# A change to a kernel

A Trainium2 kernel in raw Bass. Each change is traced through the code before it is run; then its result is given, and at the end why.

## The inputs

From the reference program:

~~~python
D_MODEL = 1024
BATCH = 1
SEQ = 1024
DEPTH = 2
DEC_BATCH = 1
DEC_SEQ = 64
PAST_LEN = 256
CHUNK = 64
Q_BLOCK = 128
N_EVEN = (DEPTH + 1) // 2
N_ODD = DEPTH // 2
HEAD_DIM = 64
H_A = 4
DK_A = HEAD_DIM
DV_A = 2 * HEAD_DIM
H_B = 8
DK_B = HEAD_DIM
H_C = D_MODEL // HEAD_DIM
C_PAST_CHUNKS = 8
C_BAND_PAST = C_PAST_CHUNKS * CHUNK
REL_CLIP = 256
D_FF = 4 * D_MODEL
NORM_EPS = 1e-6
A_QK = H_A * 2 * DK_A
A_V = H_A * DV_A
B_QK = H_B * DK_B
D_IN_EVEN = 2 * A_QK + A_V + 3 * B_QK + H_B
D_MIX = A_V + B_QK
NEG_INF = -1e30
kernel_name = 'hybrid_streaming_encoder_step'
_drawn_inputs = setup_inputs
def setup_inputs(seed: int = 0) -> dict:
    key = jax.random.key(seed)
    ks = jax.random.split(key, 32)
    def nrm(k, shape, scale=1.0):
        return scale * jax.random.normal(k, shape, jnp.float32)
    w_c = min(C_BAND_PAST, PAST_LEN)
    return {
        'x_prompt': nrm(ks[0], (BATCH, SEQ, D_MODEL)),
        'x_sample': nrm(ks[1], (DEC_BATCH, DEC_SEQ, D_MODEL)),
        'cache_a_k': nrm(ks[2], (N_EVEN, DEC_BATCH, PAST_LEN, H_A, 2 * DK_A)),
        'cache_a_v': nrm(ks[3], (N_EVEN, DEC_BATCH, PAST_LEN, H_A, DV_A)),
        'cache_b_k': nrm(ks[4], (N_EVEN, DEC_BATCH, PAST_LEN, H_B, DK_B)),
        'cache_b_v': nrm(ks[5], (N_EVEN, DEC_BATCH, PAST_LEN, H_B, DK_B)),
        'cache_b_logf': jax.nn.log_sigmoid(2.0 + nrm(ks[6], (N_EVEN, DEC_BATCH, PAST_LEN, H_B), 0.5)),
        'cache_c_k': nrm(ks[7], (N_ODD, DEC_BATCH, w_c, H_C, HEAD_DIM)),
        'cache_c_v': nrm(ks[8], (N_ODD, DEC_BATCH, w_c, H_C, HEAD_DIM)),
        'w_in_even': nrm(ks[9], (N_EVEN, D_MODEL, D_IN_EVEN), D_MODEL ** -0.5),
        'b_forget': 2.0 + nrm(ks[10], (N_EVEN, H_B), 0.1),
        'lam_q1': nrm(ks[11], (N_EVEN, DK_A), 0.1),
        'lam_k1': nrm(ks[12], (N_EVEN, DK_A), 0.1),
        'lam_q2': nrm(ks[13], (N_EVEN, DK_A), 0.1),
        'lam_k2': nrm(ks[14], (N_EVEN, DK_A), 0.1),
        'subln_g': 1.0 + nrm(ks[15], (N_EVEN, DV_A), 0.05),
        'w_out_even': nrm(ks[16], (N_EVEN, D_MIX, D_MODEL), D_MIX ** -0.5),
        'w_in_odd': nrm(ks[17], (N_ODD, D_MODEL, 3 * D_MODEL), D_MODEL ** -0.5),
        'rel_bias': nrm(ks[18], (N_ODD, H_C, 2 * REL_CLIP + 1), 0.5),
        'w_out_odd': nrm(ks[19], (N_ODD, D_MODEL, D_MODEL), D_MODEL ** -0.5),
        'g_pre_mix': 1.0 + nrm(ks[20], (DEPTH, D_MODEL), 0.05),
        'g_post_mix': 1.0 + nrm(ks[21], (DEPTH, D_MODEL), 0.05),
        'g_pre_ffn': 1.0 + nrm(ks[22], (DEPTH, D_MODEL), 0.05),
        'g_post_ffn': 1.0 + nrm(ks[23], (DEPTH, D_MODEL), 0.05),
        'w_ffn_up': nrm(ks[24], (DEPTH, D_MODEL, D_FF), D_MODEL ** -0.5),
        'w_ffn_down': nrm(ks[25], (DEPTH, D_FF, D_MODEL), D_FF ** -0.5),
    }
def setup_inputs(seed=0):
    import zlib
    import numpy as np
    out = dict(_drawn_inputs(seed))
    spreads = {}
    factors = {}
    for name, (base, spread) in spreads.items():
        noise = np.random.default_rng([zlib.crc32(name.encode()), seed]).standard_normal(out[name].shape)
        drawn = base * np.exp(spread * noise) if base else spread * noise
        out[name] = __import__('jax').numpy.asarray(drawn.astype(out[name].dtype))
    for name, factor in factors.items():
        out[name] = (out[name] * factor).astype(out[name].dtype)
    return out
~~~

## The kernel

This version passes the check below. Parts that the changes do not touch are left out, as marked.

~~~python
import concourse.bass as bass
from concourse import mybir
from contextlib import ExitStack, contextmanager
P = 128
D_MODEL, D_FF = 1024, 4096
KT_D = D_MODEL // P
N_PROMPT, N_SAMPLE, N_CACHE = 1024, 64, 256
TOK = N_PROMPT + N_SAMPLE
CHUNKS = [(0, 384), (384, 384), (768, 320)]
GROUPS = 8
FF_GROUPS = 8
KCOLS = N_PROMPT + N_CACHE + N_SAMPLE
QCOLS = TOK + 64
C_BAND = 640
SAMPLE = 8
ORDER = [7, 6, 5, 4, 3, 2, 1, SAMPLE, 0]
S_AT = [24, 18, 12, 8, 4, 0, 0, 0, 0]
NEG = -1e30
EPS = 1e-6
# ... lines 20 to 30 left out
    first = SAMPLE if b == SAMPLE else k0 // P
# ... lines 32 to 34 left out
        self.what, self.block, self.m, self.tiles, self.engine = what, block, m, tiles, engine
# ... lines 36 to 58 left out
        u.bank = n % 2
        u.prev = flat[n - 2] if n >= 2 else None
    return slots, flat, count
USES = {k: bank_uses(k) for k in "ABC"}
class Section:
    def __init__(self, kind, layer, reps, per, units=0, att="", g0=0, proj=False, f=0, last=False, nxt=0):
        self.kind, self.layer, self.reps, self.per = kind, layer, reps, per
        self.units = units
        self.att, self.g0, self.proj = att, g0, proj
        self.f, self.last, self.nxt = f, last, nxt
        self.base, self.unit, self.loaded = {}, 0, 0
    def at(self, i, name, k=0):
        v = self.base.get(name, 0) + k
        return v if self.reps == 1 else i * self.per.get(name, 0) + v
# ... lines 73 to 76 left out
STAGE = [0, 1, 2, 0]
def stage_loads(units):
    return {f"ld{s}": 16 * sum(STAGE[u] == s for u in units) for s in range(3)}
def add(*counts):
# ... lines 81 to 86 left out
def make_sections():
# ... lines 88 to 102 left out
    for layer in (0, 1):
# ... lines 104 to 113 left out
        for f, reps in ((0, 1), (1, FF_GROUPS - 2), (FF_GROUPS - 1, 1)):
            last = f == FF_GROUPS - 1
# ... lines 116 to 119 left out
    for s in out:
# ... lines 121 to 123 left out
        base = add(base, {name: v * s.reps for name, v in s.per.items()})
# ... lines 125 to 127 left out
def section(kind, layer, last=False):
    return next(s for s in SECTIONS if s.kind == kind and s.layer == layer and (not last or s.last))
NORMS = {0: dict(pre=("pre_mix", 0)), 1: dict(post=("post_mix", 0), pre=("pre_ffn", 0)),
         2: dict(post=("post_ffn", 0), pre=("pre_mix", 1)), 3: dict(post=("post_mix", 1), pre=("pre_ffn", 1)),
         4: dict(post=("post_ffn", 1))}
JOBS = [(n, c, part) for n in range(5) for c in range(3) for part in ("post", "pre") if part in NORMS[n]]
GAINS = [(which, layer) for which in ("pre_mix", "post_mix", "pre_ffn", "post_ffn") for layer in (0, 1)]
# ... lines 135 to 142 stand in the diff
LAST_TICK = 4 * 2 + 6
# ... lines 144 to 149 stand in the diff
    f32, f32r, bf16 = mybir.dt.float32, mybir.dt.float32r, mybir.dt.bfloat16
    ALU, ACT, AX = mybir.AluOpType, mybir.ActivationFunctionType, mybir.AxisListType
    ctx = ExitStack()
    with ctx:
        spot = [-(-nc.sbuf_base // 32) * 32]
        def place(name, offset, shape, dt=f32, size=4):
            for n in shape[1:]:
                size *= n
            assert offset + size <= nc.sbuf_usable_end, (name, offset, size)
            return nc.alloc_sbuf_tensor_at(name, shape, dt, offset=offset), offset + -(-size // 32) * 32
        def own(name, shape, dt=f32, size=4):
            t, spot[0] = place(name, spot[0], shape, dt, size)
            return t
        XH, XL = own("XH", [P, 8 * TOK], f32r), own("XL", [P, 8 * TOK], f32r)
# ... lines 164 to 166 left out
        ident, ones = own("ident", [P, P]), own("ones", [P, P])
        identb, trib = own("identb", [P, P], bf16, 2), own("trib", [P, P], bf16, 2)
        G = own("G", [P, 8 * KT_D])
        subg, bF, nlam = own("subg", [P, 1]), own("bF", [8, 1]), own("nlam", [P, 1])
        halfpow = own("halfpow", [P, 3])
        ST, RS = own("ST", [P, 3]), own("RS", [P, 3])
# ... lines 173 to 175 left out
        r, xb = spot[0], 8 * TOK * 4
        XRES, _ = place("XRES", r, [P, 8 * TOK])
        U, _ = place("U", r, [P, 8 * TOK], f32r)
        ACC, z = place("ACC", r + xb, [P, 8 * TOK])
        QT, z1 = place("QT", z, [P, TOK])
        KT, z1 = place("KT", z1, [P, KCOLS])
# ... lines 182 to 190 stand in the diff
        Kh, a = place("Kh", a, [P, KCOLS], f32r)
        Kl, a = place("Kl", a, [P, KCOLS], f32r)
        V, a = place("V", a, [P, 11, P])
        BIAS, a = place("BIAS", a, [P, 2, KCOLS])
        f0 = a
        PR, a = place("PR", a, [P, 2, 2, N_PROMPT])
        PT, a = place("PT", a, [P, 2, 8, P])
        OT, a = place("OT", a, [P, TOK])
        ON, a = place("ON", a, [P, P])
        assert a <= z
        ZF, f1 = place("ZF", f0, [8, KCOLS])
        FA, f1 = place("FA", f1, [8, KCOLS])
        LF, f1 = place("LF", f1, [8, KCOLS])
        NC, f1 = place("NC", f1, [8, KCOLS])
# ... lines 205 to 210 left out
        x_scr = [nc.dram_tensor(f"x_scr{n}", (P, 8 * TOK), f32).ap() for n in range(3)]
# ... lines 212 to 215 left out
        ps = ctx.enter_context(nc.psum_tensor("ps", [P, 8, 512], f32))
        def semaphore(name):
            return ctx.enter_context(nc.semaphore("s_" + name))
        names = ("D evA evD "
# ... lines 220 to 223 left out
                 "ms rs on2 "
                 "ost os0 os1 ohi olo "
                 "uhi um uu").split()
# ... lines 227 to 233 stand in the diff
            if not isinstance(value, int) or value > 0:
                eng.wait_ge(sem[name], value)
        @contextmanager
# ... lines 237 to 242 left out
        def ct(buf, c, k, n=1):
            o, w = CHUNKS[c]
            return buf[:, 8 * o + k * w:8 * o + (k + n) * w]
# ... lines 246 to 251 stand in the diff
                wait(eng, name, nth_of(n, 2, "pre") + 1)
            for c in range(3):
                wait(eng, f"xst{c}", 16 * n)
            wait(eng, "fst", 48)
        def transposed(use, bank):
            rows = [P if use.what == "V" and t != SAMPLE + 2 else N_SAMPLE if use.what == "V" else t[1] for t in use.tiles]
            first = use.tiles[0] if use.what == "V" else use.tiles[0][0] // P
            buf = V[:, :, :] if use.what == "V" else PT[:, use.m, :, :]
            full = sum(n == P for n in rows)
            out = []
            if full:
                out.append((buf[:, first:first + full, :].rearrange("p t q -> p (t q)"), bank[:, 0:full * P]))
            if full < len(rows):
                last = use.tiles[-1] if use.what == "V" else first + full
                out.append((buf[0:N_SAMPLE, last, :], bank[0:N_SAMPLE, full * P:(full + 1) * P]))
            return out
        @block.sync
        def _(sp):
            def load_unit(sec, i, k, u, prev):
                n = sec.pick(i, sec.loaded + k, sec.per["wlo"])
                wait(sp, "wlo", sec.pick(i, sec.loaded + k - prev + 1, sec.per["wlo"]))
                sp.dma_start(WS[STAGE[u]][:, :], w_in[n, :, :]).then_inc(sem[f"ld{STAGE[u]}"], 16)
# ... lines 274 to 284 stand in the diff
            sp.wait_ge(sem["rel"], 3)
            sp.dma_start(rel_t.ap(), RB1[:, :]).then_inc(sem["rels"], 16)
            sp.wait_ge(sem["rels"], 16)
            sp.dma_start(toep_scr, bass.AP(rel_t, P - 1, [[768, 16], [-1, P], [1, C_BAND]])).then_inc(sem["toep"], 16)
            for sec in SECTIONS:
                if sec.kind == "T0":
                    wait(sp, "uu", sec.at(None, "uu"))
# ... lines 292 to 363 left out
        def _(pool):
            def lo_unit(sec, i, k, u):
                pool.wait_ge(sem["whi"], sec.pick(i, sec.loaded + k + 1, sec.per["wlo"]))
                pool.tensor_tensor(WL[u][:, :], WS[STAGE[u]][:, :], WH[u][:, :].bitcast(f32), ALU.subtract)\
                    .then_inc(sem["wlo"], 1)
            def norm(n, c, what):
                o, w = CHUNKS[c]
                cols = slice(8 * o, 8 * (o + w))
                if what == "post_load" and n in (2, 4):
                    pool.wait_ge(sem["D"], section("FF", n // 2 - 1, True).at(None, "D", 12 + 8 * (c + 1)))
                    pool.wait_ge(sem[f"xst{c}"], 16 * (n - 1))
                    pool.dma_start(ct(XRES, c, 0, 8), x_scr[n - 2][:, cols]).then_inc(sem[f"xl{c}"], 16)
                elif what in ("post_pow", "pre_pow"):
                    j = JOBS.index((n, c, what[:-4]))
                    pool.wait_ge(sem["st"], j + 1)
                    full = w // P
                    ins = pool.tensor_tensor(RS[:, 0:full], ST[:, 0:full], halfpow[:, 0:full], ALU.pow)
                    if w % P:
                        h = w % P
                        ins = pool.tensor_tensor(RS[0:h, full:full + 1], ST[0:h, full:full + 1], halfpow[0:h, 0:1], ALU.pow)
                    ins.then_inc(sem["pw"], 1)
                elif what == "post_x":
                    j = nth_of(n, c, "post")
                    pool.wait_ge(sem["xs"], j + 1)
                    pool.wait_ge(sem[f"xl{c}"], 16 * (n + 1))
                    pool.tensor_tensor(ct(XRES, c, 5, 3), ct(XRES, c, 5, 3), ct(ACC, c, 5, 3), ALU.add).then_inc(sem["xuP"], 1)
                    pool.wait_ge(sem["xuP"], j + 1)
                    pool.wait_ge(sem["xuD"], j + 1)
                    dst = y_out if n == 4 else x_scr[n - 1]
                    pool.dma_start(dst[:, cols], ct(XRES, c, 0, 8)).then_inc(sem[f"xst{c}"], 16)
                elif what == "pre_lo":
                    j = nth_of(n, c, "pre")
                    pool.wait_ge(sem["hh"], j + 1)
                    pool.tensor_tensor(ct(XL, c, 4, 4), ct(ACC, c, 4, 4), ct(XH, c, 4, 4).bitcast(f32), ALU.subtract)\
                        .then_inc(sem["hlP"], 1)
                    if n in (1, 3):
                        pool.wait_ge(sem["hlP"], j + 1)
                        pool.wait_ge(sem["hlD"], j + 1)
                        pool.memset(ct(ACC, c, 0, 8), 0.0).then_inc(sem["az"], 1)
# ... lines 403 to 421 stand in the diff
                        if s >= 6:
                            lo_unit(sec, None, s - 6, s - 6)
                        if sec.layer == 1:
                            norm_at(2, NORM_ON + s)
                elif sec.kind == "ATT":
                    if sec.g0 % GROUPS == 0:
                        norms_over(pool, sec)
                        pool.memset(Qh[:, TOK:QCOLS].bitcast(f32), 0.0).then_inc(sem["pad"], 1)
                        pool.memset(Ql[:, TOK:QCOLS].bitcast(f32), 0.0).then_inc(sem["pad"], 1)
                    with runs(pool, sec) as i:
# ... lines 432 to 443 left out
                        if not sec.proj:
                            lo_unit(sec, i, 0, 3)
                            for o in range(8):
                                pool.wait_ge(sem["ohi"], sec.at(i, "ohi", o + 1))
                                src = (QT, VT)[o % 2] if o < 7 else OT
                                for c, (t0, w) in enumerate(CHUNKS):
                                    ins = pool.tensor_tensor(ct(XL, c, o), src[:, t0:t0 + w], ct(XH, c, o).bitcast(f32), ALU.subtract)
                                ins.then_inc(sem["olo"], 1)
                elif sec.kind == "OUT":
                    n = 1 + 2 * sec.layer
                    pool.wait_ge(sem["D"], sec.at(None, "D", 1))
                    for c, (t0, w) in enumerate(CHUNKS):
                        if n == 3:
                            pool.wait_ge(sem[f"xst{c}"], 32)
# ... lines 458 to 463 stand in the diff
                else:
                    with runs(pool, sec) as i:
                        for t in range(12):
                            if t >= 8:
                                lo_unit(sec, i, t - 8, t - 8)
# ... lines 469 to 474 stand in the diff
                                norm_at(2 + 2 * sec.layer, t - 3)
                    if sec.last and sec.layer == 1:
                        for tick in range(NORM_ON, LAST_TICK + 1):
                            norm_at(4, tick)
        @block.scalar
        def _(act):
            def hi_unit(sec, i, k, u, uses, release):
                st = STAGE[u]
                act.wait_ge(sem[f"ld{st}"], sec.at(i, f"ld{st}", 16 * uses))
                wait(act, "D", release)
# ... lines 485 to 513 stand in the diff
                if u == 0:
                    act.activation(QT[:, t0:t0 + w], bank[:, 0:w], ACT.Copy, scale=0.125).then_inc(sem["evA"], 1)
                elif u == 1 and c < 2:
                    act.copy(KT[:, t0:t0 + w], bank[:, 0:w]).then_inc(sem["evA"], 1)
                elif u == 1:
                    act.copy(KT[:, t0:N_PROMPT], bank[:, 0:N_PROMPT - t0])
                    act.copy(KT[:, N_PROMPT + N_CACHE:], bank[:, N_PROMPT - t0:w]).then_inc(sem["evA"], 1)
                else:
                    act.copy(VT[:, t0:t0 + w], bank[:, 0:w]).then_inc(sem["evA"], 1)
            first = Section("START", 0, 1, {})
            act.nop().then_inc(sem["xA"], 1)
            for u in range(3):
# ... lines 526 to 534 stand in the diff
            act.copy(RB1[:, 0:383], RB0[:, 512:513].to_broadcast([16, 383])).then_inc(sem["rel"], 1)
            act.wait_ge(sem["const"], 96)
            act.wait_ge(sem["rels"], 16)
            for sec in SECTIONS:
                if sec.kind == "T0":
# ... lines 540 to 545 stand in the diff
                            norm_at(2, NORM_ON + s)
                    if sec.layer == 0:
                        for c, (t0, w) in enumerate(CHUNKS):
                            act.wait_ge(sem["D"], 10 + c)
                            act.activation(ZF[:, t0:t0 + w], ps[0:8, (9 + c) % 2, 0:w], ACT.Identity, bias=bF[:, 0:1])\
                                .then_inc(sem["evA"], 1)
# ... lines 552 to 554 left out
                        act.activation(FA[:, 0:TOK], FA[:, 0:TOK], ACT.Exp, scale=-1.0).then_inc(sem["fexp"], 1)
                        act.wait_ge(sem["fexp"], 1)
                        act.activation(FA[:, 0:TOK], FA[:, 0:TOK], ACT.Ln, bias=1.0).then_inc(sem["flog"], 1)
                elif sec.kind == "ATT":
# ... lines 559 to 562 left out
                    with runs(act, sec) as i:
                        def empty(use):
# ... lines 565 to 574 left out
                            for dst, src in transposed(use, bank):
                                ins = act.copy(dst, src)
# ... lines 577 to 594 left out
                        def output_hi(o):
# ... lines 596 to 600 left out
                            src = (QT, VT)[o % 2] if o < 7 else OT
                            for c, (t0, w) in enumerate(CHUNKS):
                                ins = act.copy(ct(XH, c, o), src[:, t0:t0 + w])
                            ins.then_inc(sem["ohi"], 1)
                        wait(act, "S", sec.at(i, "S"))
                        act.wait_ge(sem["evA"], sec.at(i, "evA"))
# ... lines 607 to 611 left out
                        for s in range(11):
# ... lines 613 to 629 left out
                            if sec.proj and s < 9:
                                empty_dense(s)
                                if s >= 6:
                                    hi_unit(sec, i, s - 6, s - 6, 1, sec.at(i, "D", s + 1))
                            if not sec.proj and 1 <= s < 8:
                                output_hi(s - 1)
                        if not sec.proj:
                            output_hi(7)
                elif sec.kind == "OUT":
                    for t in range(24):
                        q, c, u = t // 12, t % 12 // 4, t % 4
# ... lines 641 to 646 stand in the diff
                        norm_at(1 + 2 * sec.layer, t - 15)
                else:
                    with runs(act, sec) as i:
                        for t in range(12):
                            c, u = t // 4, t % 4
                            w = CHUNKS[c][1]
# ... lines 653 to 655 left out
                            act.activation(TU[:, t % 2, 0:w], ps[:, t % 6, 0:w], ACT.Relu).then_inc(sem["evA"], 1)
                            act.wait_ge(sem["evA"], sec.at(i, "evA", t + 1))
                            if sec.f == 0:
                                act.wait_ge(sem[f"xst{c}"], 16 * (1 + 2 * sec.layer))
                            act.activation(ct(U, c, u), TU[:, t % 2, 0:w], ACT.Square).then_inc(sem["uhi"], 1)
                            if c == 2:
                                hi_unit(sec, i, u, u, 2 if u == 3 else 1, sec.at(i, "D", t + 1))
# ... lines 663 to 669 stand in the diff
                            if sec.last:
                                norm_at(2 + 2 * sec.layer, t - 3)
                    if sec.last and sec.layer == 1:
                        for tick in range(NORM_ON, LAST_TICK + 1):
                            norm_at(4, tick)
        @block.vector
        def _(dve):
            def norm(n, c, what):
                part, step = what.split("_")
                w = CHUNKS[c][1]
# ... lines 680 to 698 stand in the diff
                    for q in range(full + (h > 0)):
                        v = P if q < full else h
                        ins = dve.tensor_scalar(DG[0:v, q * P:q * P + v], ident[0:v, 0:v], RS[0:v, q:q + 1], None, ALU.mult)
                    ins.then_inc(sem["dg"], 1)
                elif step in ("x", "h"):
                    src = ACC if step == "x" else XRES
                    dve.wait_ge(sem["rb"], j + 1)
                    if step == "h" and n:
                        dve.wait_ge(sem["xuP"], nth_of(n, c, "post") + 1)
# ... lines 708 to 714 stand in the diff
                        ins.then_inc(sem["xs"], 1)
                        dve.wait_ge(sem["xs"], nth_of(n, c, "post") + 1)
                        dve.wait_ge(sem[f"xl{c}"], 16 * (n + 1))
                        dve.tensor_tensor(ct(XRES, c, 0, 5), ct(XRES, c, 0, 5), ct(ACC, c, 0, 5), ALU.add).then_inc(sem["xuD"], 1)
                elif step == "lo":
                    dve.wait_ge(sem["hh"], nth_of(n, c, "pre") + 1)
                    dve.tensor_tensor(ct(XL, c, 0, 4), ct(ACC, c, 0, 4), ct(XH, c, 0, 4).bitcast(f32), ALU.subtract)\
                        .then_inc(sem["hlD"], 1)
            def norm_at(n, tick):
                for c, what in norm_pieces("dve", n, tick):
                    norm(n, c, what)
            for name in ("ttr", "xD"):
# ... lines 727 to 735 stand in the diff
                    for k in range(2):
                        dve.tensor_tensor_reduce(out=LQ[:, 2 * k, :], in0=LQ[:, 2 * k, :], in1=LQ[:, 2 * k + 1, :],
                                                 scale=1.0, scalar=0.0, op0=ALU.mult, op1=ALU.add,
                                                 accum_out=LP[:, k:k + 1]).then_inc(sem["lamdot"], 1)
                    dve.wait_ge(sem["evA"], 12)
                    dve.scalar_tensor_tensor(out=FA[:, 0:TOK], in0=ZF[:, 0:TOK], scalar=-1.0, in1=ZF[:, 0:TOK],
                                             op0=ALU.mult, op1=ALU.max).then_inc(sem["fabs"], 1)
# ... lines 743 to 746 left out
                    dve.tensor_scalar(nlam[:, :], nlam[:, :], -LAM_INIT, None, ALU.add).then_inc(sem["lam"], 1)
                    dve.wait_ge(sem["flog"], 1)
                    for t0, t1, to in ((0, N_PROMPT, 0), (N_PROMPT, TOK, N_PROMPT + N_CACHE)):
# ... lines 750 to 759 left out
                elif sec.kind == "ATT":
# ... lines 761 to 765 left out
                    with runs(dve, sec) as i:
# ... lines 767 to 769 left out
                            dve.wait_ge(sem["S"], sec.at(i, "S", 2 * s + m + 1))
# ... lines 771 to 777 left out
                        def set_free(s):
                            if s < 2:
                                wait(dve, "xpe", sec.at(i, "xpe"))
                            else:
                                last = [use for use in USES[kind][1] if use.what == "T" and use.block == ORDER[s - 2]][-1]
                                dve.wait_ge(sem["xpe"], sec.at(i, "xpe", last.n + 1))
                        def empty(use, s):
                            dve.wait_ge(sem["xpe"], sec.at(i, "xpe", use.n + 1))
                            bank = ps[:, 6 + use.bank, :]
                            if use.what != "PV":
                                for dst, src in transposed(use, bank):
                                    ins = dve.tensor_copy(dst, src)
                                ins.then_inc(sem["xD"], 1)
# ... lines 791 to 793 left out
                            if kind != "A":
                                dve.tensor_scalar(ON[:, 0:64], bank[:, 0:64], RI[:, q:q + 1], None, ALU.mult)
                                dve.tensor_scalar(ON[:, 64:P], bank[:, 64:P], RI[:, q + 1:q + 2], None, ALU.mult).then_inc(sem["xD"], 1)
# ... lines 797 to 803 stand in the diff
                            dve.wait_ge(sem["ex"], sec.at(i, "ex", 2 * s + 2))
                            dve.reciprocal(RI[:, q:q + 2], L[:, q:q + 2]).then_inc(sem["ri"], 1)
                            if kind == "A":
                                dve.wait_ge(sem["ri"], sec.at(i, "ri", s + 1))
                                dve.scalar_tensor_tensor(out=CS[:, s % 2:s % 2 + 1], in0=L[:, q:q + 1], scalar=RI[:, q + 1:q + 2],
                                                         in1=nlam[:, 0:1], op0=ALU.mult, op1=ALU.mult).then_inc(sem["cs"], 1)
                                dve.wait_ge(sem["cs"], sec.at(i, "cs", s + 1))
                                dve.scalar_tensor_tensor(out=PR[:, s % 2, 0, 0:n], in0=PR[:, s % 2, 1, 0:n], scalar=CS[:, s % 2:s % 2 + 1],
                                                         in1=PR[:, s % 2, 0, 0:n], op0=ALU.mult, op1=ALU.add).then_inc(sem["comb"], 1)
                        def normed(k):
                            dve.wait_ge(sem["rs"], sec.at(i, "rs", k + 1))
                            dve.tensor_scalar(ON[:, :], ON[:, :], RSO[:, k % 2:k % 2 + 1], None, ALU.mult).then_inc(sem["on2"], 1)
# ... lines 816 to 820 left out
                        if kind == "C":
                            for m in range(2):
                                dve.memset(BIAS[0:64, m, C_BAND - 64:C_BAND], NEG)
                                ins = dve.memset(BIAS[64:P, m, 0:64], NEG)
# ... lines 825 to 850 left out
                elif sec.kind == "FF":
                    with runs(dve, sec) as i:
# ... lines 853 to 855 left out
                            dve.wait_ge(sem["evA"], sec.at(i, "evA", t + 1))
# ... lines 857 to 863 left out
                        for t in range(12):
                            c, u = t // 4, t % 4
                            w = CHUNKS[c][1]
                            for v in (2 * t, 2 * t + 1):
                                dve.wait_ge(sem["D"], sec.at(i, "D", 12 + v + 1))
                                if sec.f == 0:
                                    dve.wait_ge(sem["az"], 3 * sec.layer + c + 1)
                                else:
                                    dve.wait_ge(sem["evD"], sec.at(i, "evD", v + 1 - 24))
                                acc = ct(ACC, c, 2 * u + v % 2)
                                dve.tensor_tensor(acc, ps[:, v % 6, 0:w], acc, ALU.add).then_inc(sem["evD"], 1)
                            if sec.last:
                                norm_at(2 + 2 * sec.layer, t - 3)
                    if sec.last and sec.layer == 1:
                        for tick in range(NORM_ON, LAST_TICK + 1):
                            norm_at(4, tick)
        @block.tensor
        def _(pe):
            def norm(n, c, what):
# ... lines 883 to 902 stand in the diff
                    norm(n, c, what)
            def product(bank, w, c, slot, k, m, src, tiles, lo):
                t, p = m // 3, m % 3
                wt = (WH, WH, WL)[p][slot][:, (k + t) * P:(k + t + 1) * P]
                xt = ct((src, lo[0], src)[p], c, t + (0, lo[1], 0)[p])
                return pe.matmul(bank[:, 0:w], wt, xt, start=m == 0, stop=m == 3 * tiles - 1, skip_group_check=False)
            def step(bank, c, slot):
                for m in range(N_MM):
                    ins = product(bank, CHUNKS[c][1], c, slot, 0, m, XH, KT_D, (XL, 0))
                ins.then_inc(sem["D"], 1)
            def weights(sec, i, u):
                per = {"ATT": 3, "FF": 8}.get(sec.kind, 0)
                pe.wait_ge(sem["wlo"], sec.pick(i, sec.unit + u + 1, per))
            def h_ready(n, c):
                pe.wait_ge(sem["hlD"], nth_of(n, c, "pre") + 1)
                pe.wait_ge(sem["hlP"], nth_of(n, c, "pre") + 1)
# ... lines 919 to 927 stand in the diff
                        c, u = (s // 3, s % 3) if s < 9 else (s - 9, 3)
                        if s >= 2:
                            pe.wait_ge(sem["evA"], sec.at(None, "evA", s - 1))
                        else:
                            wait(pe, "evD", sec.at(None, "evD", s - 5))
                        if c == 0:
                            weights(sec, None, u)
                        if u == 0:
                            h_ready(2 * sec.layer, c)
# ... lines 937 to 942 stand in the diff
                        pe.wait_ge(sem["pad"], 2 * (sec.layer + 1))
                        pe.wait_ge(sem["hs"], nth_of(2 * sec.layer, 2, "pre") + 1)
                    with runs(pe, sec) as i:
                        def scores(s, m):
                            q0, k0, n, _ = block_of(kind, ORDER[s])
                            wait(pe, "ttr", sec.at(i, "ttr", 2 * (s - 1) + m + 1 if s else 0))
# ... lines 949 to 951 left out
                            for b, o in enumerate(range(0, n, 512)):
                                w = min(512, n - o)
                                out = ps[:, 2 + 2 * m + b, :]
# ... lines 955 to 960 left out
                                ins = pe.matmul(out[:, 0:w], Ql[rows, q], Kh[rows, k], start=False, stop=True)
                            ins.then_inc(sem["S"], 1)
                        def use_bank(use, s):
# ... lines 964 to 970 left out
                            if use.what == "V":
                                pe.wait_ge(sem["evA"], sec.at(i, "evA"))
                                for k, t in enumerate(use.tiles):
                                    t0, v = (t * P, P) if t < 8 else (N_PROMPT, N_SAMPLE)
                                    ins = pe.transpose(bank[0:v, k * P:(k + 1) * P], VT[:, t0:t0 + v], ident[:, :])
                            elif use.what == "T":
                                k, st = s - 1, (s - 1) % 2
# ... lines 978 to 981 left out
                                for n, (o, v, _) in enumerate(use.tiles):
                                    ins = pe.transpose(bank[0:v, n * P:(n + 1) * P], PR[:, st, use.m, o:o + v], ident[:, :])
                            elif use.what == "OT":
# ... lines 985 to 990 left out
                                ins = pe.transpose(bank[:, 0:P], ON[:, :], ident[:, :])
                            else:
# ... lines 993 to 998 left out
                                for m in range(1 if kind == "A" else 2):
                                    f = slice(0, P) if kind == "A" else slice(64 * m, 64 * m + 64)
                                    for n, (o, v, t) in enumerate(use.tiles):
                                        ins = pe.matmul(bank[:, f], PT[0:v, m, o // P, :], V[0:v, t, f],
                                                        start=n == 0, stop=n == len(use.tiles) - 1)
                            ins.then_inc(sem["xpe"], 1)
                        for s in range(11):
                            uses = USES[kind][0][s]
                            last = 23 if s and S_AT[min(s, 8)] < 12 else 10
# ... lines 1008 to 1013 left out
                                    pe.wait_ge(sem["evA"], sec.at(i, "evA"))
                                elif s >= 2:
                                    pe.wait_ge(sem["evA"], sec.at(i, "evA", s - 1))
                                if c == 0:
                                    weights(sec, i, u)
                            for m in range(N_MM + 1):
# ... lines 1020 to 1025 left out
                                if s < 9 and sec.proj and m < N_MM:
                                    ins = product(ps[:, s % 2, :], CHUNKS[c][1], c, u, 0, m, XH, KT_D, (XL, 0))
# ... lines 1028 to 1030 left out
                    pe.wait_ge(sem["evA"], sec.at(None, "evA"))
# ... lines 1032 to 1036 left out
                            pe.wait_ge(sem["evA"], sec.at(None, "evA", t - 5))
# ... lines 1038 to 1046 left out
                                pe.wait_ge(sem["evA"], sec.at(i, "evA", t - 5))
                            else:
                                pe.wait_ge(sem["evD"], sec.at(i, "evD", t - 5))
# ... lines 1050 to 1064 left out
                                    pe.wait_ge(sem["evA"], sec.at(i, "evA", 7 + v))
                                else:
                                    pe.wait_ge(sem["evD"], sec.at(i, "evD", v - 5))
# ... lines 1068 to 1121 left out
        bf_in=a["b_forget"][0].reshape(8, 1), lam_in=np.concatenate([a[n] for n in ("lam_q1", "lam_k1", "lam_q2", "lam_k2")]),
        kcache=kcache, vcache=vcache, logf_cache=a["cache_b_logf"][0, 0].T, alibi=alibi, rel_bias=a["rel_bias"][0],
        ident_in=np.eye(P, dtype=np.float32), identb_in=np.eye(P).astype(ml_dtypes.bfloat16), tri_in=causal)
# ... lines 1125 to 1150 left out
~~~

## The check

Each version is built for the chip and then run in the instruction-level simulator with its race detector on. The run must end, and the outputs must be finite and agree with the reference within bounds. A version can fail by a data race, a semaphore race, a deadlock, NaN or inf, wrong values, a read of memory that it has not written, or a refusal by the build. The simulator fills memory that was never written with NaN and refuses most reads of bytes that still belong to an earlier tile.

## Change 1, to the kernel above

~~~diff
--- before.py
+++ after.py
@@ -135,8 +135,8 @@
 def nth_of(n, c, part):
     return [j for j in JOBS if j[2] == part].index((n, c, part))
 PLAN = {
-    "act": [(0, "post_sq"), (3, "pre_sq"), (6, "pre_hi")],
-    "dve": [(0, "post_red"), (1, "post_diag"), (2, "post_x"), (3, "pre_red"), (4, "pre_diag"), (5, "pre_h"), (6, "pre_lo")],
+    "act": [(2, "pre_sq"), (5, "pre_hi")],
+    "dve": [(1, "post_diag"), (2, "post_x"), (3, "pre_red"), (4, "pre_diag"), (5, "pre_h"), (6, "pre_lo")],
     "pe": [(1, "post_stat"), (2, "post_bc"), (4, "pre_stat"), (5, "pre_bc")],
     "pool": [(0, "post_load"), (1, "post_pow"), (2, "post_x"), (4, "pre_pow"), (6, "pre_lo")],
 }
@@ -144,6 +144,11 @@
 def norm_pieces(engine, n, tick):
     return [(c, what) for c in range(3) for at, what in PLAN[engine]
             if 4 * c + at == tick and what.split("_")[0] in NORMS[n]]
+SQUARES = 3 * KT_D
+def square_of(n, t):
+    if n % 2:
+        return t % 12 // 4, t % 4 == 0 and t < 12
+    return t // KT_D, t % KT_D == 0
 NORM_ON = 9
 def build_program(nc, x_in, w_in, gains_in, subg_in, bf_in, lam_in, kcache, vcache, logf_cache, alibi, rel_bias,
                   ident_in, identb_in, tri_in, y_out, k_out, v_out, logf_out, vband_out):
@@ -182,9 +187,9 @@
         VT, z1 = place("VT", z1, [P, TOK])
         TU, z2 = place("TU", z, [P, 2, 384])
         TS, _ = place("TS", z2, [P, 2, 384])
-        SQ, z1 = place("SQ", z1, [P, 4 * 384])
-        PSa, z1 = place("PSa", z1, [P, 384])
-        PSb, z1 = place("PSb", z1, [P, 384])
+        SQ, z1 = place("SQ", z1, [P, 2, 384])
+        PSO, z1 = place("PSO", z1, [P, TOK])
+        PSX, z1 = place("PSX", z1, [P, 384])
         DG, z1 = place("DG", z1, [P, 384])
         Qh, a = place("Qh", r, [P, QCOLS], f32r)
         Ql, a = place("Ql", a, [P, QCOLS], f32r)
@@ -227,7 +232,7 @@
         sem = {n: semaphore(n) for n in names}
         sem.update({n: semaphore(n) for n in (
             "xl0 xl1 xl2 xst0 xst1 xst2 "
-            "sq red ps sta st pw dg rb xs xuD xuP hs hh hlD hlP az").split()})
+            "sqo sum sqx ps sta st pw dg rb xs xuD xuP hs hh hlD hlP az").split()})
         sem.update({n: semaphore(n) for n in "const pad ones fabs fexp flog fl flogf fscan fst lamdot lamexp lam rbias rel rels toep vb".split()})
         block = ctx.enter_context(nc.Block())
         def wait(eng, name, value):
@@ -246,6 +251,8 @@
         def gain(which, k):
             j = KT_D * GAINS.index(which) + k
             return G[:, j:j + 1]
+        def stat_column(j):
+            return 384 + 4 * (j % 2)
         def norms_over(eng, first_attention):
             n = 0 if first_attention.layer == 0 else 2
             for name in ("hh", "hlD", "hlP"):
@@ -274,11 +281,11 @@
             def load_quad(sec, i, k, units=4):
                 for u in range(units):
                     load_unit(sec, i, k + u, u, (1, 4, 4, 3)[u])
+            for dst, src in ((ident, ident_in), (identb, identb_in), (trib, tri_in), (G, gains_in), (subg, subg_in), (bF, bf_in)):
+                sp.dma_start(dst[:, :], src).then_inc(sem["const"], 16)
             for u in range(3):
                 sp.dma_start(WS[u][:, :], w_in[u, :, :]).then_inc(sem[f"ld{u}"], 16)
             sp.dma_start(RB0[:, :], rel_bias).then_inc(sem["rbias"], 16)
-            for dst, src in ((ident, ident_in), (identb, identb_in), (trib, tri_in), (G, gains_in), (subg, subg_in), (bF, bf_in)):
-                sp.dma_start(dst[:, :], src).then_inc(sem["const"], 16)
             sp.wait_ge(sem["wlo"], 1)
             sp.dma_start(WS[0][:, :], w_in[3, :, :]).then_inc(sem["ld0"], 16)
             sp.dma_start(vband_out, vcache[8:16, :, :, :]).then_inc(sem["vb"], 16)
@@ -403,19 +410,28 @@
             def norm_at(n, tick):
                 for c, what in norm_pieces("pool", n, tick):
                     norm(n, c, what)
+            def sum_square(n, t):
+                c, first = square_of(n, t)
+                o, w = CHUNKS[c]
+                pool.wait_ge(sem["sqo"], SQUARES * (n - 1) + t + 1)
+                if first:
+                    pool.tensor_copy(PSO[:, o:o + w], SQ[:, t % 2, 0:w]).then_inc(sem["sum"], 1)
+                else:
+                    pool.wait_ge(sem["sum"], SQUARES * (n - 1) + t)
+                    pool.tensor_tensor(PSO[:, o:o + w], PSO[:, o:o + w], SQ[:, t % 2, 0:w], ALU.add).then_inc(sem["sum"], 1)
             first = Section("START", 0, 1, dict(wlo=4))
             for c, (o, w) in enumerate(CHUNKS):
                 pool.dma_start(ct(XRES, c, 0, 8), x_in[:, 8 * o:8 * (o + w)]).then_inc(sem[f"xl{c}"], 16)
             pool.memset(ones[:, :], 1.0).then_inc(sem["ones"], 1)
             pool.memset(halfpow[:, :], -0.5).then_inc(sem["ones"], 1)
             pool.wait_ge(sem["ones"], 2)
-            lo_unit(first, None, 0, 0)
+            for u in range(3):
+                lo_unit(first, None, u, u)
             for c in range(3):
                 norm(0, c, "pre_pow")
                 norm(0, c, "pre_lo")
-                if c == 0:
-                    for u in (1, 2, 3):
-                        lo_unit(first, None, u, u)
+                if c == 1:
+                    lo_unit(first, None, 3, 3)
             for sec in SECTIONS:
                 if sec.kind == "T0":
                     for s in range(9):
@@ -458,6 +474,7 @@
                         src = x_in if n == 1 else x_scr[1]
                         pool.dma_start(ct(XRES, c, 0, 8), src[:, 8 * t0:8 * (t0 + w)]).then_inc(sem[f"xl{c}"], 16)
                     for t in range(24):
+                        sum_square(n, t)
                         if t % 12 >= 8:
                             lo_unit(sec, None, 4 * (t // 12) + t % 4, t % 4)
                         norm_at(n, t - 15)
@@ -469,6 +486,9 @@
                             if sec.f == 0:
                                 norm_at(1 + 2 * sec.layer, NORM_ON + t)
                         for t in range(12):
+                            if sec.last:
+                                sum_square(2 + 2 * sec.layer, 2 * t)
+                                sum_square(2 + 2 * sec.layer, 2 * t + 1)
                             if t >= 8 and t - 8 < sec.nxt:
                                 lo_unit(sec, i, 4 + t - 8, t - 8)
                             if sec.last:
@@ -485,29 +505,22 @@
                 act.copy(WH[u][:, :], WS[st][:, :]).then_inc(sem["whi"], 1)
             def norm(n, c, what):
                 w = CHUNKS[c][1]
-                if what in ("post_sq", "pre_sq"):
-                    part = what[:-3]
-                    j = JOBS.index((n, c, part))
-                    if part == "pre":
-                        if n == 0:
-                            act.wait_ge(sem[f"xl{c}"], 16)
-                        else:
-                            act.wait_ge(sem["xuD"], nth_of(n, c, "post") + 1)
-                            act.wait_ge(sem["xuP"], nth_of(n, c, "post") + 1)
-                    elif n in (1, 3):
-                        act.wait_ge(sem["evA"], section("OUT", n // 2).at(None, "evA", 12 + 4 * (c + 1)))
+                if what == "pre_sq":
+                    if n == 0:
+                        act.wait_ge(sem[f"xl{c}"], 16)
                     else:
-                        act.wait_ge(sem["evD"], section("FF", n // 2 - 1, True).at(None, "evD", 8 * (c + 1)))
-                    for h in range(2):
-                        wait(act, "red", 2 * j + h)
-                        act.activation(SQ[:, 0:4 * w], ct(ACC if part == "post" else XRES, c, 4 * h, 4), ACT.Square)\
-                            .then_inc(sem["sq"], 1)
+                        act.wait_ge(sem["xuD"], nth_of(n, c, "post") + 1)
+                        act.wait_ge(sem["xuP"], nth_of(n, c, "post") + 1)
+                    act.activation(ct(ACC, c, 0, 8), ct(XRES, c, 0, 8), ACT.Square).then_inc(sem["sqx"], 1)
                 elif what == "pre_hi":
                     act.wait_ge(sem["hs"], nth_of(n, c, "pre") + 1)
                     act.copy(ct(XH, c, 0, 8), ct(ACC, c, 0, 8)).then_inc(sem["hh"], 1)
             def norm_at(n, tick):
                 for c, what in norm_pieces("act", n, tick):
                     norm(n, c, what)
+            def square(n, t, src):
+                wait(act, "sum", SQUARES * (n - 1) + t - 1)
+                return act.activation(SQ[:, t % 2, 0:CHUNKS[square_of(n, t)[0]][1]], src, ACT.Square)
             def empty_qkv(s, bank):
                 c, u = s // 3, s % 3
                 t0, w = CHUNKS[c]
@@ -526,9 +539,8 @@
                 hi_unit(first, None, u, u, 1, 0)
             for c in range(3):
                 norm(0, c, "pre_sq")
-                norm(0, c, "pre_hi")
-                if c == 0:
-                    hi_unit(first, None, 3, 3, 2, 0)
+            norm(0, 0, "pre_hi")
+            hi_unit(first, None, 3, 3, 2, 0)
             act.wait_ge(sem["rbias"], 16)
             act.copy(RB1[:, 383:767], RB0[:, 129:513][:, ::-1]).then_inc(sem["rel"], 1)
             act.copy(RB1[:, 767:768], RB0[:, 128:129]).then_inc(sem["rel"], 1)
@@ -540,6 +552,8 @@
                     for s in range(9):
                         act.wait_ge(sem["D"], sec.at(None, "D", s + 1))
                         empty_qkv(s, ps[:, s % 2, :])
+                        if sec.layer == 0 and s in (0, 2):
+                            norm(0, 1 + s // 2, "pre_hi")
                         if s >= 6:
                             hi_unit(sec, None, s - 6, s - 6, 1, sec.at(None, "D", s + 1))
                         if sec.layer == 1:
@@ -641,6 +655,7 @@
                         w = CHUNKS[c][1]
                         act.wait_ge(sem["D"], sec.at(None, "D", t + 1))
                         act.copy(ct(ACC, c, 4 * q + u), ps[:, t % 6, 0:w]).then_inc(sem["evA"], 1)
+                        square(1 + 2 * sec.layer, t, ps[:, t % 6, 0:w]).then_inc(sem["sqo"], 1)
                         if c == 2:
                             uses = (2 if STAGE[u] == 0 else 1) * q + (2 if u == 3 else 1)
                             hi_unit(sec, None, 4 * q + u, u, uses, sec.at(None, "D", t + 1))
@@ -663,7 +678,10 @@
                             if sec.f == 0:
                                 norm_at(1 + 2 * sec.layer, NORM_ON + t)
                         for t in range(12):
-                            u = t % 4
+                            c, u = t // 4, t % 4
+                            for v in (2 * t, 2 * t + 1) if sec.last else ():
+                                act.wait_ge(sem["evD"], sec.at(i, "evD", v + 1))
+                                square(2 + 2 * sec.layer, v, ct(ACC, c, v % 8)).then_inc(sem["sqo"], 1)
                             if t >= 8 and u < sec.nxt:
                                 uses = {0: 3, 3: 4}.get(u, 2)
                                 hi_unit(sec, i, 4 + u, u, uses, sec.at(i, "D", 12 + 2 * (t + 1)))
@@ -680,19 +698,17 @@
                 j = JOBS.index((n, c, "pre" if step == "lo" else part))
                 if step == "red":
                     wait(dve, "sta", j)
-                    for h, buf in enumerate((PSa, PSb)):
-                        dve.wait_ge(sem["sq"], 2 * j + h + 1)
-                        dve.tensor_reduce(buf[:, 0:w], SQ[:, 0:4 * w].rearrange("p (k w) -> p w k", k=4), AX.X, ALU.add)\
-                            .then_inc(sem["red"], 1)
-                    dve.wait_ge(sem["red"], 2 * j + 2)
-                    dve.tensor_tensor(PSa[:, 0:w], PSa[:, 0:w], PSb[:, 0:w], ALU.add).then_inc(sem["ps"], 1)
+                    dve.wait_ge(sem["sqx"], nth_of(n, c, "pre") + 1)
+                    dve.tensor_reduce(PSX[:, 0:w], ct(ACC, c, 0, 8).rearrange("p (k w) -> p w k", k=8), AX.X, ALU.add)\
+                        .then_inc(sem["ps"], 1)
                 elif step == "diag":
                     full, h = w // P, w % P
                     dve.wait_ge(sem["sta"], j + 1)
                     wait(dve, "pw", j)
-                    ins = dve.tensor_scalar(ST[:, 0:full], ps[:, 6, 0:full], 1.0 / D_MODEL, EPS, ALU.mult, ALU.add)
+                    s0 = stat_column(j)
+                    ins = dve.tensor_scalar(ST[:, 0:full], ps[:, 6, s0:s0 + full], 1.0 / D_MODEL, EPS, ALU.mult, ALU.add)
                     if h:
-                        ins = dve.tensor_scalar(ST[0:h, full:full + 1], ps[0:h, 6, full:full + 1], 1.0 / D_MODEL, EPS, ALU.mult, ALU.add)
+                        ins = dve.tensor_scalar(ST[0:h, full:full + 1], ps[0:h, 6, s0 + full:s0 + full + 1], 1.0 / D_MODEL, EPS, ALU.mult, ALU.add)
                     ins.then_inc(sem["st"], 1)
                     dve.wait_ge(sem["pw"], j + 1)
                     wait(dve, "rb", j)
@@ -708,7 +724,7 @@
                         dve.wait_ge(sem["xuD"], nth_of(n, c, "post") + 1)
                     for k in range(KT_D):
                         ins = dve.scalar_tensor_tensor(out=ct(ACC, c, k), in0=ct(src, c, k), scalar=gain(NORMS[n][part], k),
-                                                       in1=ps[:, 7, 0:w], op0=ALU.mult, op1=ALU.mult)
+                                                       in1=ps[:, 6 + j % 2, 0:w], op0=ALU.mult, op1=ALU.mult)
                     if step == "h":
                         ins.then_inc(sem["hs"], 1)
                     else:
@@ -727,9 +743,9 @@
                 dve.nop().then_inc(sem[name], 1)
             dve.wait_ge(sem["const"], 96)
             dve.tensor_scalar(subg[:, :], subg[:, :], 1.0 - LAM_INIT, None, ALU.mult).then_inc(sem["lam"], 1)
-            for c in range(3):
-                for what in ("pre_red", "pre_diag", "pre_h", "pre_lo"):
-                    norm(0, c, what)
+            for c, what in ((0, "red"), (1, "red"), (0, "diag"), (0, "h"), (2, "red"), (0, "lo"),
+                            (1, "diag"), (1, "h"), (1, "lo"), (2, "diag"), (2, "h"), (2, "lo")):
+                norm(0, c, "pre_" + what)
             for sec in SECTIONS:
                 if sec.kind == "T0" and sec.layer == 0:
                     dve.wait_ge(sem["fl"], 80)
@@ -797,7 +813,7 @@
                                 return
                             dve.tensor_scalar(ON[:, :], bank[:, 0:P], RI[:, q:q + 1], None, ALU.mult).then_inc(sem["xD"], 1)
                             dve.wait_ge(sem["xD"], sec.at(i, "xD", use.nth))
-                            dve.tensor_tensor_reduce(out=SQ[:, 0:P], in0=ON[:, :], in1=ON[:, :], scale=1.0 / P, scalar=EPS,
+                            dve.tensor_tensor_reduce(out=SQ[:, 0, 0:P], in0=ON[:, :], in1=ON[:, :], scale=1.0 / P, scalar=EPS,
                                                      op0=ALU.mult, op1=ALU.add, accum_out=MS[:, k % 2:k % 2 + 1]).then_inc(sem["ms"], 1)
                         def sums(s):
                             q, n = 2 * (s % 2), block_of(kind, ORDER[s])[2]
@@ -883,20 +899,26 @@
                 part, step = what.split("_")
                 w, j = CHUNKS[c][1], JOBS.index((n, c, part))
                 if step == "stat":
-                    pe.wait_ge(sem["ps"], j + 1)
-                    wait(pe, "st", j)
+                    if part == "post":
+                        src = PSO[:, CHUNKS[c][0]:CHUNKS[c][0] + w]
+                        pe.wait_ge(sem["sum"], SQUARES * (n - 1) + (12 + 4 * (c + 1) if n % 2 else 8 * (c + 1)))
+                    else:
+                        src = PSX[:, 0:w]
+                        pe.wait_ge(sem["ps"], nth_of(n, c, "pre") + 1)
+                    wait(pe, "st", j - 1)
                     for q in range(-(-w // P)):
                         v = min(P, w - q * P)
-                        ins = pe.matmul(ps[0:v, 6, q:q + 1], PSa[:, q * P:q * P + v], ones[:, 0:1], start=True, stop=True)
+                        s0 = stat_column(j) + q
+                        ins = pe.matmul(ps[0:v, 6, s0:s0 + 1], src[:, q * P:q * P + v], ones[:, 0:1], start=True, stop=True)
                     ins.then_inc(sem["sta"], 1)
                 else:
                     pe.wait_ge(sem["dg"], j + 1)
-                    if j:
-                        pn, pc, pp = JOBS[j - 1]
+                    if j >= 2:
+                        pn, pc, pp = JOBS[j - 2]
                         pe.wait_ge(sem["xs" if pp == "post" else "hs"], nth_of(pn, pc, pp) + 1)
                     for q in range(-(-w // P)):
                         v = min(P, w - q * P)
-                        ins = pe.matmul(ps[:, 7, q * P:q * P + v], ones[0:v, :], DG[0:v, q * P:q * P + v], start=True, stop=True)
+                        ins = pe.matmul(ps[:, 6 + j % 2, q * P:q * P + v], ones[0:v, :], DG[0:v, q * P:q * P + v], start=True, stop=True)
                     ins.then_inc(sem["rb"], 1)
             def norm_at(n, tick):
                 for c, what in norm_pieces("pe", n, tick):
@@ -919,9 +941,9 @@
             for name in ("S", "xpe"):
                 pe.nop().then_inc(sem[name], 1)
             pe.wait_ge(sem["ones"], 2)
-            for c in range(3):
-                norm(0, c, "pre_stat")
-                norm(0, c, "pre_bc")
+            norm(0, 0, "pre_stat")
+            norm(0, 0, "pre_bc")
+            norm(0, 1, "pre_stat")
             for sec in SECTIONS:
                 if sec.kind == "T0":
                     for s in range(3 * sec.units):
@@ -937,6 +959,8 @@
                         step(ps[:, s % 2, :], c, u)
                         if sec.layer == 1:
                             norm_at(2, NORM_ON + s)
+                        elif s < 3:
+                            norm(0, *((1, "pre_bc"), (2, "pre_stat"), (2, "pre_bc"))[s])
                 elif sec.kind == "ATT":
                     kind = sec.att
                     if sec.g0 % GROUPS == 0:
~~~

### Trace

1. The hunks in order.
 - PLAN: ACT loses `post_sq` and moves `pre_sq` to tick 2; DVE loses `post_red`.
 - `SQUARES` = 24 and `square_of` are added.
 - SQ shrinks to [P,2,384]; PSa and PSb become PSO [P,TOK] and PSX [P,384].
 - Semaphores `sq` and `red` go; `sqo`, `sum`, `sqx` come.
 - `stat_column(j)` gives columns 384 or 388.
 - The constant loads on SP move to the front.
 - Pool gets `sum_square`, a new lo_unit order in START, and calls in OUT and the last FF.
 - ACT: `pre_sq` writes squares into ACC; `square` is called in OUT (from PSUM) and in the last FF (from ACC); two `pre_hi` move into T0.
 - DVE: `red` reads ACC; statistics come from bank 6 at columns 384 and up; `x`/`h` read bank `6 + j % 2`; START is reordered.
 - The attention scratch becomes `SQ[:, 0, 0:P]`.
 - PE: stat goes to bank 6 at the new columns, bc to bank `6 + j % 2`; part of START moves into T0 s = 0..2.

2. Space and shapes. Old scratch: 6144 + 1536 + 1536 = 9216 bytes. New: 3072 + 4352 + 1536 = 8960. DG therefore moves down. Statistics columns reach 388 + 3 = 391, under 512; bc uses at most 0..383. No byte overlap inside bank 6. Pool reads only SBUF (SQ, PSO), which is legal.

3. Can START deadlock? PE does stat0, bc0, stat1. DVE does red0, red1, diag0, h0, then red2, which waits `sta` >= 2: stat1 gives it. lo0 waits `hh` >= 1, from ACT's `norm(0, 0, "pre_hi")`. T0 s = 0 needs `hlD`, `hlP` >= 1 and `wlo` >= 1, all reachable. After that step PE runs bc1, which needs `dg` >= 2; diag1 needs `sta` >= 2 and Pool's pow1, issued after its lo0. ACT at s = 0 copies hi for c = 1 after `hs` >= 2, which h1 gives once `rb` >= 2. Then stat2 follows at s = 1 and bc2 at s = 2, before s = 3 needs `hlD` >= 2. Pool's lo_unit 3 needs `whi` >= 4, issued by ACT before T0. No cycle.

4. SQ slots. `wait(act, "sum", SQUARES * (n - 1) + t - 1)` before square t means sum t-2 is finished, the last reader of slot t%2. For n = 2, t = 0 it waits 23: sum index 22 (slot 0) is done. Closed. `sum_square` at t waits `sqo` >= 24(n-1)+t+1 and chains PSO through `sum`. For n = 1 the PE's post_stat waits 12 + 4(c+1): 16, 20, 24, matching q = 1, u = 3 of each chunk. `first` is true at t = 0, 4, 8. For n = 2 the wait is 24 + 8(c+1) and `first` comes at 0, 8, 16. Correct totals.

5. ACC as square scratch. `pre_sq` waits `xuD` and `xuP`, which follow the last reads of ACC by the residual adds. DVE's `red` waits `sqx`; `h` overwrites ACC only after `rb`, which follows `ps` and `sta`. In FF the square of tile v waits `evD` v+1, and post_x overwrites ACC only after stat waited for `sum`. Closed.

6. Statistics columns alone. Job j waits `st` >= j-1, so diag j-2, the last reader of the same columns, is done. bc j waits for the `xs`/`hs` of job j-2, the last reader of the same bank's bc columns. By bytes this holds. Does it hold by bank? Bank 6 now carries both statistics and every even job's bc.

7. START by hand. bc0 (j = 0) writes `ps[:, 6, 0:384]` and increments `rb`. DVE's h0 waits `rb` >= 1 and reads `in1=ps[:, 6 + j % 2, 0:w]`, bank 6, eight times. Next on PE is stat1: it waits `ps` >= 2 (red1 was issued before diag0, and `dg` >= 1 was already seen) and `st` >= 0, then writes `ps[0:v, 6, 388 + q]`. No wait puts stat1 after `hs` >= 1. So a TensorE write and VectorE reads meet in bank 6, same quadrants, with nothing between them. The Trainium skill's PSUM page says that two engines on one bank and quadrant collide even at disjoint columns. Formerly statistics were in bank 6 and bc in bank 7, and stat j waited `st` >= j.

8. The middle of the run. JOBS gives n = 1 numbers 3..8. At tick 5 PE issues pre_bc of c = 0 (j = 4, bank 6), then post_stat of c = 1 (j = 5, bank 6), which waits `sum` and `st` >= 4. DVE's pre_h for j = 4 reads bank 6 at that time. The same conflict recurs.

9. OUT evacuation. ACT now issues
 `act.copy(ct(ACC, c, 4 * q + u), ps[:, t % 6, 0:w]).then_inc(sem["evA"], 1)` and then
 `square(1 + 2 * sec.layer, t, ps[:, t % 6, 0:w]).then_inc(sem["sqo"], 1)`.
 PE's wait is `pe.wait_ge(sem["evA"], sec.at(None, "evA", t - 5))`. At t = 6 that is one increment: copy 0. It then writes bank 0, which square 0 also reads. `sqo` is waited only by Pool, and PE sees `sum` first in post_stat at t = 16. Does `weights` cover it? It is a `wlo` wait; the second quad's units come from t >= 8, so nothing reaches PE at t = 6. The lines just before this wait are left out, but they are unchanged and cannot name the new `sqo` or `sum`. The release for the bank is thus given one instruction before the last read: an unordered read and write of the same PSUM bytes, even if in time PE is usually several tiles behind.

10. Remaining places. In START pre_hi for c = 1 and 2 writes XH in T0 before `h_ready` at s = 3 and 6. Moving the constant loads only changes order; `const` still totals 96. The attention SQ slice is within [P,2,384]. These close.

11. Weighing. Space, counts and liveness hold. Two ordering faults remain: stat1 beside h0 in bank 6, met first in START, and the square's read of a bank that `evA` already released in OUT. Both are accesses that nothing orders. A data race or PSUM bank conflict is the expected failure; a pass would need the detector to miss both.

Verdict before the run: it fails with a data race (chance of passing: 17 in 100).

### Result

The version failed with a data race.

~~~text
PsumBankConflict: PSUM bank conflict (core 0): DVE READ(ps) and the earlier PE WRITE(ps) both use PSUM bank 6, partitions 0-31, and nothing orders them: the earlier instruction is PE instruction #9 and engine DVE is only synchronized with PE instructions through #6.
Prior Instruction I-7017 :  PE Matmult out=[dt.float32@ps_set+3462:[[4096, 128], [1, 1]]] in=[dt.float32@ones_63_set:[[128, 128], [1, 1]], dt.float32@PSX_91_set+256:[[384, 128], [1, 128]]] start_tensor_calc=True stop_tensor_calc=True tile_size=(128, 128) tile_position=(0, 0)  update:S[s_sta]++1
Current Instruction I-3977 : DVE TensorScalarPtr wait:S[s_rb]>=1 out=[dt.float32@ACC_83_set:[[8704, 128], [1, 384]]] in=[dt.float32@XRES_81_set:[[8704, 128], [1, 384]], dt.float32@G_66_set:[[64, 128], [1, 1]], dt.float32@ps_set+3072:[[4096, 128], [1, 384]]] op0=AluOpType.mult reverse0=False op1=AluOpType.mult reverse1=False apply_transpose=False is_tensor_scalar_addr=False is_scalar_tensor_tensor=True is_tensor_tensor_scan=False negate_second_output=False 
~~~

## Trying a fix

Step 7 of the trace found this fault: DVE's `in1=ps[:, 6 + j % 2, 0:w]` (`ps_set+3072`, only `s_rb` >= 1) meets PE #9, the stat1 matmul at `ps_set+3462`, column 390. A repair must give each job one bank for both uses, and order its reuse. Step 9's early release in OUT is mended too.

~~~diff
--- before.py
+++ after.py
@@ -707,7 +707,7 @@
                     wait(dve, "pw", j)
                     s0 = stat_column(j)
-                    ins = dve.tensor_scalar(ST[:, 0:full], ps[:, 6, s0:s0 + full], 1.0 / D_MODEL, EPS, ALU.mult, ALU.add)
+                    ins = dve.tensor_scalar(ST[:, 0:full], ps[:, 6 + j % 2, s0:s0 + full], 1.0 / D_MODEL, EPS, ALU.mult, ALU.add)
                     if h:
-                        ins = dve.tensor_scalar(ST[0:h, full:full + 1], ps[0:h, 6, s0 + full:s0 + full + 1], 1.0 / D_MODEL, EPS, ALU.mult, ALU.add)
+                        ins = dve.tensor_scalar(ST[0:h, full:full + 1], ps[0:h, 6 + j % 2, s0 + full:s0 + full + 1], 1.0 / D_MODEL, EPS, ALU.mult, ALU.add)
                     ins.then_inc(sem["st"], 1)
                     dve.wait_ge(sem["pw"], j + 1)
@@ -899,4 +899,7 @@
                 part, step = what.split("_")
                 w, j = CHUNKS[c][1], JOBS.index((n, c, part))
+                if j >= 2:
+                    pn, pc, pp = JOBS[j - 2]
+                    pe.wait_ge(sem["xs" if pp == "post" else "hs"], nth_of(pn, pc, pp) + 1)
                 if step == "stat":
                     if part == "post":
@@ -910,11 +913,8 @@
                         v = min(P, w - q * P)
                         s0 = stat_column(j) + q
-                        ins = pe.matmul(ps[0:v, 6, s0:s0 + 1], src[:, q * P:q * P + v], ones[:, 0:1], start=True, stop=True)
+                        ins = pe.matmul(ps[0:v, 6 + j % 2, s0:s0 + 1], src[:, q * P:q * P + v], ones[:, 0:1], start=True, stop=True)
                     ins.then_inc(sem["sta"], 1)
                 else:
                     pe.wait_ge(sem["dg"], j + 1)
-                    if j >= 2:
-                        pn, pc, pp = JOBS[j - 2]
-                        pe.wait_ge(sem["xs" if pp == "post" else "hs"], nth_of(pn, pc, pp) + 1)
                     for q in range(-(-w // P)):
                         v = min(P, w - q * P)
@@ -1060,4 +1060,5 @@
                         if t >= 6:
                             pe.wait_ge(sem["evA"], sec.at(None, "evA", t - 5))
+                            wait(pe, "sqo", SQUARES * 2 * sec.layer + t - 5)
                         if c == 0:
                             weights(sec, None, 4 * q + u)
~~~

Job j now uses only bank 6 + j % 2: its stat waits for the `xs` or `hs` of job j-2, and its bc follows its own diag through `dg`. In OUT, tile t also waits for square t-6, while ACT keeps the copy before the square, so `sqo` still covers ACC. START has no new cycle, since h0 precedes stat2. The left-out waits around OUT and FF, and hidden faults elsewhere in the large change, remain risks. Chance of passing: 72 in 100.

The patched version passed the check.

The run confirms the bank and wait changes together; it was not on a chip. They cure the fault and keep two jobs in flight. The cause's "must give each job one bank" is too strong: statistics in bank 6 and broadcasts in bank 7, with the former waits, would also do. No run tested the `sqo` wait alone. FF's printed `evA` wait at `t - 5` also omits `sqo`; its cover likely comes from post_stat calls in left-out lines.

## Why change 1 failed

The deciding rule goes by bank and quadrant, not by bytes: two engines may not be in one bank and quadrant without an order between them, even at disjoint columns. It comes from the message and the Trainium skill's PSUM page. Before the change, the norms wrote broadcasts only to bank 7 and statistics only to bank 6, and the wait for `st` >= j put each statistics write in bank 6 after the previous diag read. On a chip the harm comes when the accesses overlap: by that page, status 1004 with wrong reads.

The trace in hindsight. Step 7 decided it, naming the pair that the message shows. The numbers of steps 2 and 8 hold on a recount: scratch 9216 against 8960 bytes, jobs 3..8 for n = 1, and `st` >= 4 for j = 5. Step 2's 391 is the end of the range; the last column written is 390, as in the message.

Step 8's recurrence is the same fault later, which the failing run did not reach. Nor did it reach step 9's second fault, `evA` raised before `square` reads the bank. Step 9's remark on `sum` at t = 16 rests on left-out tensor-engine lines, though the t = 6 case needs only the printed wait. The patched version closes it by a tensor-engine wait on `sqo`; the copy stays ahead of `square`, so `sqo` still covers the write of ACC.

To carry over. When PSUM scratch of two kinds is merged into one bank, check that any two accesses by different engines to one bank and quadrant are ordered, including those at disjoint columns. When a second read of a PSUM bank is added, check that the increment releasing the bank comes after it, or that the next writer also waits for that read.
